# A change to a kernel

A Trainium2 kernel in Tile for eight cores. Each change is traced through the code before it is run; then its result is given, and at the end why.

## The inputs

From the reference program:

~~~python
D_MODEL = 1024
BATCH = 1
SEQ = 1024
DEPTH = 1
DEC_BATCH = 1
DEC_SEQ = 2048
PAST_LEN = 128
FOURIER_GROUPS = 4
FOURIER_GROUP_DIM = 128
FOURIER_WIDTH = FOURIER_GROUPS * FOURIER_GROUP_DIM
N_HEADS = 8
N_KV_HEADS = 2
HEAD_DIM = 64
ATTN_WIDTH = N_HEADS * HEAD_DIM
KV_WIDTH = N_KV_HEADS * HEAD_DIM
WINDOW = 128
BLOCK = 128
N_BUCKETS = 32
MAX_DISTANCE = 128
MIX_WIDTH = FOURIER_WIDTH + ATTN_WIDTH
IN_WIDTH = FOURIER_WIDTH + ATTN_WIDTH + 2 * KV_WIDTH
N_EXPERTS = 16
CAPACITY_FACTOR = 2
D_EXPERT = 1024
EPS = 1e-6
kernel_name = "hybrid_fnet_swa_ec_encoder"
_drawn_inputs = setup_float32
def setup_float32(seed: int = 0) -> dict:
    key = jax.random.key(0)
    ks = jax.random.split(key, 16)
    f32 = jnp.float32
    nrm = lambda k, shape, scale: jax.random.normal(k, shape, f32) * scale
    return {
        "x_prompt": nrm(ks[0], (BATCH, SEQ, D_MODEL), 1.0),
        "x_sample": nrm(ks[1], (DEC_BATCH, DEC_SEQ, D_MODEL), 1.0),
        "w_in": nrm(ks[2], (DEPTH, D_MODEL, IN_WIDTH), D_MODEL ** -0.5),
        "w_fourier": nrm(ks[3], (DEPTH, FOURIER_GROUPS, FOURIER_GROUP_DIM, FOURIER_GROUP_DIM), FOURIER_GROUP_DIM ** -0.5),
        "attn_sink": nrm(ks[4], (DEPTH, N_HEADS), 0.5),
        "rel_bias": nrm(ks[5], (N_BUCKETS, N_HEADS), 0.1),
        "w_out": nrm(ks[6], (DEPTH, MIX_WIDTH, D_MODEL), MIX_WIDTH ** -0.5),
        "norm_mix": 1.0 + nrm(ks[7], (DEPTH, D_MODEL), 0.02),
        "norm_ffn": 1.0 + nrm(ks[8], (DEPTH, D_MODEL), 0.02),
        "w_router": nrm(ks[9], (DEPTH, D_MODEL, N_EXPERTS), D_MODEL ** -0.5),
        "w_gate": nrm(ks[10], (DEPTH, N_EXPERTS, D_MODEL, D_EXPERT), D_MODEL ** -0.5),
        "w_up": nrm(ks[11], (DEPTH, N_EXPERTS, D_MODEL, D_EXPERT), D_MODEL ** -0.5),
        "w_down": nrm(ks[12], (DEPTH, N_EXPERTS, D_EXPERT, D_MODEL), D_EXPERT ** -0.5),
        "norm_final": 1.0 + nrm(ks[13], (D_MODEL,), 0.02),
    }
def setup_float32(seed=0):
    import zlib
    import numpy as np
    out = dict(_drawn_inputs(seed))
    spreads = {}
    factors = {'attn_sink': 8.0,
     'rel_bias': 5.646,
     'norm_mix': 4.055,
     'norm_ffn': 3.86,
     'norm_final': 2.745}
    for name, (base, spread) in spreads.items():
        noise = np.random.default_rng([zlib.crc32(name.encode()), seed]).standard_normal(out[name].shape)
        drawn = base * np.exp(spread * noise) if base else spread * noise
        out[name] = __import__('jax').numpy.asarray(drawn.astype(out[name].dtype))
    for name, factor in factors.items():
        out[name] = (out[name] * factor).astype(out[name].dtype)
    return out
def setup_inputs():
    return {k: jnp.asarray(v).astype(jnp.bfloat16) for k, v in setup_float32(0).items()}
~~~

## The kernel

This version passes the check below. Parts that the changes do not touch are left out, as marked.

~~~python
import ml_dtypes
import numpy as np
import concourse.bass as bass
from concourse import mybir
BF = mybir.dt.bfloat16
F16 = mybir.dt.float16
F32 = mybir.dt.float32
U32 = mybir.dt.uint32
AF = mybir.ActivationFunctionType
ALU = mybir.AluOpType
AX = mybir.AxisListType
EPS = 1e-6
NEG = -1e30
GROUPS = [list(range(8))]
KM = 15
NIT = 6
SLO = -101.0
SHI = 0.5
def input_shard_spec():
    e = (None, ("core_a", "core_b", "hbm"), None, None)
    return {"w_gate": e, "w_up": e, "w_down": e}
def t5_bucket(rel):
# ... lines 23 to 27 left out
def make_consts():
# ... lines 29 to 44 left out
    R, q = p // 16, p % 16
# ... lines 46 to 57 left out
    oh = np.zeros((33, 512), np.float32)
    oh[t5_bucket(rel), np.arange(512)] = 1
# ... lines 60 to 66 left out
    c["iota"] = np.tile(np.arange(256), (128, 1)).astype(np.float16)
# ... lines 68 to 86 left out
    for it in range(NIT):
# ... lines 88 to 90 left out
def kernel(tc, ins, outs):
    nc = tc.nc
    C = make_consts()
    K = {n: nc.inline_tensor(a, name="cst_" + n) for n, a in C.items()}
    pid = nc.partition_id()
    xp, xs = ins["x_prompt"][0], ins["x_sample"][0]
    Hd = [nc.dram_tensor("h_p", [1024, 1024], F16), nc.dram_tensor("h_s", [2048, 1024], F16)]
    Pd = [[nc.dram_tensor("p_p", [1024, 1024], BF)],
          [nc.dram_tensor("p_s0", [2048, 512], BF), nc.dram_tensor("p_s1", [2048, 512], BF)]]
    bd = nc.dram_tensor("bias_d", [8, 512], BF)
# ... lines 101 to 103 left out
    cp = ctx.enter_context(tc.sbuf_pool(name="cst", bufs=1))
    pb = ctx.enter_context(tc.sbuf_pool(name="mid", bufs=1))
    wg0 = ctx.enter_context(tc.sbuf_pool(name="wg0", bufs=1))
    psp = ctx.enter_context(tc.psum_pool(name="ps", bufs=8))
    def ps(shape, dt=F32):
        return psp.tile(shape, dt, tag="bank", name="bank")
    alt = [0]
    def evac(out, in_, eng=None):
        alt[0] += 1
        e = eng or ("v" if alt[0] % 2 else "s")
        if e == "v":
            return nc.vector.tensor_copy(out, in_)
        return nc.scalar.copy(out, in_)
    pacm = tc.sbuf_pool(name="ph1", bufs=1)
    pa = pacm.__enter__()
    def cload(pool, name, shape, dt, src=None, eng=None):
        t = pool.tile(shape, dt, name="c_" + name)
        (eng or nc.sync).dma_start(out=t[:], in_=K[name][:, :] if src is None else src)
        return t
    XS = [pa.tile([128, 8, 128], BF, name="XSp"), pa.tile([128, 8, 256], BF, name="XSs")]
    XC = [pa.tile([128, 8, 384], BF, name="XCp"), pa.tile([128, 8, 512], BF, name="XCs")]
    WI = pa.tile([128, 8, 1280], BF, name="WI")
    WG = WI[:].bitcast(F16)
    wi = ins["w_in"][0].rearrange("(k p) n -> p k n", p=128)
    def tload(dst, src):
        nc.sync.dma_start_transpose(out=dst, in_=src)
    tload(XS[0][:], xp.rearrange("(n s) d -> s n d", s=8)[bass.ds(pid, 1)].rearrange("o n d -> (o n) d"))
    for j in range(3):
        tload(XC[0][:, :, j * 128:(j + 1) * 128], xp[bass.ds(((pid + 7 + j) % 8) * 128, 128), :])
    gm = pa.tile([128, 8], BF, name="gm")
    nc.scalar.dma_start(out=gm[:], in_=ins["norm_mix"][0].rearrange("(k p) -> p k", p=128))
    RB = pa.tile([33, 8], BF, name="RB")
    nc.vector.memset(RB[32:33, :], NEG)
    nc.scalar.dma_start(out=RB[0:32, :], in_=ins["rel_bias"][:, :])
    oneh = cload(pa, "oneh", [33, 512], F16, eng=nc.scalar)
    for k in range(8):
        nc.sync.dma_start(out=WI[:, k, :], in_=wi[:, k, :])
    flip = cload(pa, "flip", [128, 128], F16, eng=nc.scalar)
    dft = cload(pa, "dft", [128, 256], F16, eng=nc.scalar)
    WF = pa.tile([128, 4, 128], BF, name="WF")
    nc.scalar.dma_start(out=WF[:], in_=ins["w_fourier"][0].rearrange("g c d -> c g d"))
    TW = pa.tile([128, 3, 3, 128], F16, name="TW")
    nc.sync.dma_start(out=TW[:], in_=K["tw"][bass.ds(pid * 128, 128), :].rearrange("p (t k n) -> p t k n", t=3, k=3))
    ident = cload(cp, "ident", [128, 128], F16, eng=nc.scalar)
    edge = cload(cp, "edge", [128, 4, 128], BF, src=K["edge"][bass.ds(pid * 128, 128), :].rearrange("p (v j) -> p v j", v=4))
    sink = cp.tile([128, 8], BF, name="sink")
    nc.scalar.dma_start(out=sink[:], in_=ins["attn_sink"][:, :].to_broadcast([128, 8]))
    for i in range(2):
        tload(XS[1][:, :, i * 128:(i + 1) * 128], xs.rearrange("(n s i) d -> i s n d", s=8, i=2)[i, bass.ds(pid, 1)].rearrange("o n d -> (o n) d"))
    for j in range(4):
        tload(XC[1][:, :, j * 128:(j + 1) * 128], xs[bass.ds(((pid * 2 + 15 + j) % 16) * 128, 128), :])
    d2 = cload(cp, "d2", [128, 512], F16)
    WO = pb.tile([128, 8, 1024], BF, name="WO", tag="big")
    nc.sync.dma_start(out=WO[:], in_=ins["w_out"][0].rearrange("(k p) n -> p k n", p=128))
    XR = cp.tile([128, 3, 1024], BF, name="XR")
    nc.sync.dma_start(out=XR[:, 0, :], in_=xp.rearrange("(h S q) d -> S h q d", h=8, S=8)[bass.ds(pid, 1)])
    for i in range(2):
        nc.sync.dma_start(out=XR[:, 1 + i, :], in_=xs.rearrange("(h i S q) d -> i S h q d", h=8, i=2, S=8)[i, bass.ds(pid, 1)])
    GF = cp.tile([128, 1024], BF, name="GF")
    nc.scalar.dma_start(out=GF[:], in_=ins["norm_ffn"][:, :].to_broadcast([128, 1024]))
    WR = cp.tile([128, 8, 16], BF, name="WR")
    nc.scalar.dma_start(out=WR[:], in_=ins["w_router"][0].rearrange("(k p) e -> p k e", p=128))
    pfx = cload(cp, "pfx", [128, 512], F16, eng=nc.scalar)
    steps = cload(cp, "steps", [128, NIT * 2 * KM], F32, eng=nc.scalar)
    iota = cload(cp, "iota", [128, 256], F16, eng=nc.scalar)
    val = cload(cp, "val", [128, 2 * 24 * 4], F16, eng=nc.scalar)
    scan = cload(cp, "scan", [128, 96], F32, eng=nc.scalar)
    GL = cp.tile([128, 1024], BF, name="GL")
    nc.scalar.dma_start(out=GL[:], in_=ins["norm_final"][:].unsqueeze(0).to_broadcast([128, 1024]))
    W = {}
    chain = []
    def bulk(out, in_):
        i = nc.sync.dma_start(out=out, in_=in_)
        if len(chain) >= 2:
            tc.add_manual_dep(i.ins, chain[-2].ins.name, mybir.DependencyInfo(mybir.DependencyClass.Sync, mybir.DependencyReason.DATA), reason="bulk loads in pairs")
        chain.append(i)
    def wload(pool, n, e):
        t = pool.tile([128, 8, 1024], BF, name=f"{n}{e}")
        src = ins["w_" + n][0, e].rearrange("(k p) n -> p k n", p=128)
        for c in range(0, 8, 2):
            bulk(t[:, c:c + 2, :], src[:, c:c + 2, :])
        W[n, e] = t
    wload(wg0, "gate", 0)
    Z = pa.tile([128, 512], BF, name="Z")
    nc.gpsimd.memset(Z[:], 0.0)
    for D, n in ((Pd[0][0], 16), (Pd[1][0], 16), (Pd[1][1], 16)):
        for c in range(0, 128, 32):
            bulk(D[:, :].flatten().rearrange("(p j f) -> p j f", p=128, j=n)[c:c + 32], Z[c:c + 32].unsqueeze(1).to_broadcast([32, n, 512]))
    epst = cp.tile([128, 1], F32, name="epst")
    nc.vector.memset(epst[:], EPS)
    onesb = pa.tile([128, 128], BF, name="onesb")
    nc.vector.memset(onesb[:], 1.0)
    gmf = pa.tile([128, 8], F32, name="gmf")
    nc.vector.tensor_copy(gmf[:], gm[:])
    sinkf = cp.tile([128, 8], F32, name="sinkf")
    nc.vector.tensor_scalar(sinkf[:], sink[:], -1.0, None, ALU.mult)
    pt = ps([8, 512])
    nc.tensor.matmul(pt[:], lhsT=RB[:, :], rhs=oneh[:, :], start=True, stop=True)
    bsb = pa.tile([8, 512], BF, name="bsb")
    nc.vector.tensor_copy(bsb[:], pt[:])
    nc.scalar.dma_start(out=bd[:, :], in_=bsb[:])
    B1 = pb.tile([128, 8, 384], BF, name="B1", tag="g6", bufs=2)
    src = bd[:, :]
    BQ = pa.tile([128, 8, 384], BF, name="BQ", tag="SQ", bufs=2)
    nc.scalar.dma_start(out=BQ[:], in_=bass.AP(tensor=src.tensor, offset=src.offset, ap=[[1, 128], [512, 8], [1, 384]]))
    CW = pa.tile([128, 4, 256], F16, name="CW")
    RBC = {}
    RTC = {}
    def stats(nm, X, n, tok):
        pt = ps([128, n])
        nt = n // 128
        if tok:
            pt2 = ps([128, 2 * nt])
        for kh in range(2):
            SQ = pa.tile([128, 4, n], BF, name="SQ" + nm, tag="SQ", bufs=2)
            nc.vector.tensor_tensor(SQ[:, 0:2], X[:, 4 * kh:4 * kh + 2], X[:, 4 * kh:4 * kh + 2], ALU.mult)
            nc.scalar.activation(SQ[:, 2:4], X[:, 4 * kh + 2:4 * kh + 4], AF.Square)
            for k in range(4):
                nc.tensor.matmul(pt[:], lhsT=onesb[:], rhs=SQ[:, k, :], start=kh == 0 and k == 0, stop=kh == 1 and k == 3)
            if tok:
                for t in range(nt):
                    for k in range(4):
                        nc.tensor.matmul(pt2[:, kh * nt + t:kh * nt + t + 1], lhsT=SQ[:, k, t * 128:(t + 1) * 128], rhs=onesb[:, 0:1], start=k == 0, stop=k == 3)
        r = pa.tile([128, n], F32, name="rb" + nm)
        nc.scalar.activation(r[:], pt[:], AF.Ln, bias=epst[:], scale=1.0 / 1024)
        nc.scalar.activation(r[:], r[:], AF.Exp, scale=-0.5)
        RBC[nm] = r
        if tok:
            r = pa.tile([128, nt], F32, name="rt" + nm)
            nc.vector.tensor_copy(r[:], pt2[:, 0:nt])
            nc.vector.tensor_tensor(r[:], r[:], pt2[:, nt:2 * nt], ALU.add)
            nc.scalar.activation(r[:], r[:], AF.Ln, bias=epst[:], scale=1.0 / 1024)
            nc.scalar.activation(r[:], r[:], AF.Exp, scale=-0.5)
            RTC[nm] = r
    stats("s0", XS[0], 128, False)
    stats("c0", XC[0], 384, True)
    for k in range(8):
# ... lines 241 to 245 left out
        pt = ps([128, 512])
# ... lines 247 to 249 left out
        pt = ps([128, 384])
        nc.tensor.matmul(pt[:], lhsT=flip[:], rhs=BQ[:, h, :], start=True, stop=True)
        evac(B1[:, h, :], pt[:])
    Y = pb.tile([128, 3, 2, 512], F16, name="Y", tag="g6", bufs=2)
    def fourier(seq):
        n = 128 * (1 + seq)
        zfT = pa.tile([128, 4, n], F16, name=f"zfT{seq}")
# ... lines 257 to 261 left out
        for t in range(seq, 1 + 2 * seq):
            l = t - seq
            UV = pa.tile([128, 2, 4, 128], F16, name="UV", tag="UV", bufs=2)
# ... lines 265 to 281 left out
    def qkv(seq):
        nq, nk = (128, 384) if seq == 0 else (256, 512)
        X, rb, rt = XC[seq], RBC[f"c{seq}"], RTC[f"c{seq}"]
        qT[seq] = pb.tile([128, 4, nq], F16, name=f"qT{seq}", tag="g4", bufs=4)
        KV = pb.tile([128, 3, nk], F16, name=f"KV{seq}", tag="g4", bufs=4)
        kT[seq] = (KV[:, 0, :], KV[:, 2, :])
        V[seq] = KV[:, 1, :].rearrange("p (t d) -> p t d", d=128)
        pt = ps([128, nk])
        for k in range(8):
            nc.tensor.matmul(pt[:], lhsT=WG[:, k, 1024:1152], rhs=X[:, k, :], start=k == 0, stop=k == 7)
        nc.vector.tensor_tensor(kT[seq][0], pt[:], rb[:], ALU.mult)
        nc.scalar.copy(KV[0:64, 2, :], KV[64:128, 0, :])
        nc.scalar.copy(KV[64:128, 2, :], KV[0:64, 0, :])
        for m in range(4):
            pt = ps([128, nq])
            for k in range(8):
                nc.tensor.matmul(pt[:], lhsT=WG[:, k, 512 + m * 128:640 + m * 128], rhs=X[:, k, 128:128 + nq], start=k == 0, stop=k == 7)
            nc.vector.scalar_tensor_tensor(qT[seq][:, m, :], pt[:], 0.125, rb[:, 128:128 + nq], ALU.mult, ALU.mult)
        for t in range(nk // 128):
            pt = ps([128, 128])
            for k in range(8):
                nc.tensor.matmul(pt[:], lhsT=X[:, k, t * 128:(t + 1) * 128], rhs=WG[:, k, 1152:1280], start=k == 0, stop=k == 7)
            nc.scalar.activation(V[seq][:, t, :], pt[:], AF.Copy, scale=rt[:, t:t + 1])
    A = [pb.tile([128, 1, 8, 64], F16, name="Ap"), pb.tile([128, 2, 8, 64], F16, name="As")]
    def attend(seq):
        heads = [(b, h) for b in range(1 + seq) for h in range(8)]
        st = {}
        blk = {}
        def score(i):
            b, h = heads[i]
            if h == 0:
                nm = cp.tile([128, 8], F32, name="nm", tag="nm", bufs=2)
                den = cp.tile([128, 8], F32, name="den", tag="den", bufs=2)
                blk[b] = (nm, den)
            nm, den = blk[b]
            m, par, s = h // 2, h % 2, h // 4
            rows = slice(64 * par, 64 * par + 64)
            ed = {(0, 0): [(0, 0), (1, 256)], (1, 0): [(2, 0)], (1, 1): [(3, 256)]}[seq, b]
            sp = ps([128, 384])
            nc.tensor.matmul(sp[:], lhsT=qT[seq][rows, m, b * 128:(b + 1) * 128], rhs=kT[seq][s ^ par][rows, b * 128:b * 128 + 384], start=True, stop=False)
            for j, (v, c) in enumerate(ed):
                nc.tensor.matmul(sp[:, c:c + 128], lhsT=ident[:], rhs=edge[:, v, :], start=False, stop=j == len(ed) - 1)
            tt = pb.tile([128, 384], F32, name="tt", tag="tt", bufs=3)
            nc.vector.tensor_tensor_reduce(tt[:], sp[:], B1[:, h, :], -1.0, sinkf[:, h:h + 1], ALU.add, ALU.min, accum_out=nm[:, h:h + 1])
            P = pb.tile([128, 384], F16, name="P", tag="P", bufs=4)
            nc.scalar.activation(P[:], tt[:], AF.Exp, bias=nm[:, h:h + 1], scale=-1.0, accum_out=den[:, h:h + 1])
            st[i] = P
        def apply(i):
            b, h = heads[i]
            s = h // 4
            P = st.pop(i)
            tp = ps([128, 3, 128], F16)
            for j in range(3):
                nc.tensor.transpose(tp[:, j, :], P[:, j * 128:(j + 1) * 128], ident[:])
            PT = pb.tile([128, 3, 128], F16, name="PT", tag="PT", bufs=3)
            evac(PT[:], tp[:], "s" if h % 8 in (1, 4, 6) else "v")
            if h == 0:
                blk[b, "o"] = ps([128, 8, 64])
            op = blk[b, "o"]
            for j in range(3):
                nc.tensor.matmul(op[:, h, :], lhsT=PT[:, j, :], rhs=V[seq][:, b + j, s * 64:s * 64 + 64], start=j == 0, stop=j == 2)
            if h == 7:
                nm, den = blk[b]
                ex = cp.tile([128, 8], F32, name="ex", tag="ex", bufs=2)
                nc.vector.tensor_tensor(ex[:], nm[:], sinkf[:], ALU.subtract)
                nc.scalar.activation(ex[:], ex[:], AF.Exp)
                nc.vector.tensor_tensor(den[:], den[:], ex[:], ALU.add)
                nc.vector.reciprocal(den[:], den[:])
                nc.vector.tensor_tensor(A[seq][:, b], op[:], den[:].unsqueeze(2).to_broadcast([128, 8, 64]), ALU.mult)
        LAG = 3
        for i in range(len(heads) + LAG):
            if i < len(heads):
                score(i)
            if i >= LAG:
                apply(i - LAG)
    YR = {}
    AR = {}
    def send(seq):
        if seq == 0:
            YR[0] = pb.tile([128, 1024], F16, name="YRp")
            AR[0] = pb.tile([128, 512], F16, name="ARp")
        else:
            YR[1] = pb.tile([128, 2, 1024], F16, name="YRs", tag="g4", bufs=4)
            AR[1] = pb.tile([128, 1024], F16, name="ARs")
        with tc.collective(replica_groups=GROUPS, shared_outs=[YR[seq][:], AR[seq][:]], sems=2, stream=f"s{seq}") as cc:
            s0, s1 = cc.sems
            i0 = 0
            if seq == 0:
                i0 += cc.remote_dma_broadcast_einops(YR[0][:], Y[:, 0].rearrange("p r f -> p (r f)"), remote_sem=s0, rearrange="R (S q) f -> S (R q) f")
            else:
                for i in range(2):
                    i0 += cc.remote_dma_broadcast_einops(YR[1][64 * i:64 * i + 64], Y[:, 1 + i].rearrange("p r f -> p (r f)"), remote_sem=s0, rearrange="R (S G q) f -> S (R q) G f", sizes={"G": 2})
            i1 = cc.remote_dma_broadcast_einops(AR[seq][:], A[seq][:].rearrange("p t h d -> p (t h d)"), remote_sem=s1, rearrange="R (S q) f -> S (R q) f")
            cc.wait_inc(s0, i0, acquire=[YR[seq][:]])
            cc.wait_inc(s1, i1, acquire=[AR[seq][:]])
    X1 = cp.tile([128, 3, 1024], F32, name="X1")
    SL = cp.tile([128, 3, 16], F32, name="SL")
    ssx = cp.tile([128, 3], F32, name="ssx")
    RS = [cp.tile([128, 8, 1, 2], F32, name="RSp"), cp.tile([128, 8, 2, 2], F32, name="RSs")]
    H2 = {}
    def rstd_of(ss, out):
        nc.scalar.activation(out, ss, AF.Ln, bias=epst[:], scale=1.0 / 1024)
        nc.scalar.activation(out, out, AF.Exp, scale=-0.5)
    def mid(seq):
        nt = 1 + seq
        N = 128 * nt
        MT = pb.tile([128, 8, N], F16, name="MT", tag="MT")
        for m in range(4):
            pt = ps([128, N])
            for G in range(nt):
# ... lines 392 to 399 left out
                for r in range(2):
                    nc.tensor.matmul(o, lhsT=ys[r], rhs=ds[r], start=r == 0, stop=r == 1)
            evac(MT[:, m, :], pt[:])
        for i in range(nt):
            t = seq + i
            pt = ps([128, 4, 128], F16)
            for k in range(4):
                nc.tensor.transpose(pt[:, k, :], AR[seq][:, i * 512 + k * 128:i * 512 + (k + 1) * 128], ident[:])
            evac(MT[:, 4:8, i * 128:(i + 1) * 128], pt[:])
            for n in range(2):
                pt = ps([128, 512])
                for k in range(8):
                    nc.tensor.matmul(pt[:], lhsT=MT[:, k, i * 128:(i + 1) * 128], rhs=WO[:, k, n * 512:(n + 1) * 512], start=k == 0, stop=k == 7)
                nc.vector.tensor_tensor(X1[:, t, n * 512:(n + 1) * 512], pt[:], XR[:, t, n * 512:(n + 1) * 512], ALU.add)
            junk = pb.tile([128, 1024], BF, name="junk_s", tag="junk")
            nc.scalar.activation(junk[:], X1[:, t, :], AF.Square, accum_out=ssx[:, t:t + 1])
            rs = cp.tile([128, 1], F32, name="rsx", tag="rsx", bufs=2)
            rstd_of(ssx[:, t:t + 1], rs[:])
            H2[t] = cp.tile([128, 1024], F16, name="H2", tag="H2", bufs=2)
            nc.vector.scalar_tensor_tensor(H2[t][:], X1[:, t, :], rs[:], GF[:], ALU.mult, ALU.mult)
            pt = ps([128, 8, 128], F16)
            for k in range(8):
                nc.tensor.transpose(pt[:, k, :], H2[t][:, k * 128:(k + 1) * 128], ident[:])
            hT = pb.tile([128, 8, 128], F16, name="h2T", tag="h2T", bufs=2)
            evac(hT[:, 0:4], pt[:, 0:4], "s")
            evac(hT[:, 4:8], pt[:, 4:8], "v")
            lg = ps([128, 16])
            for k in range(8):
                nc.tensor.matmul(lg[:], lhsT=hT[:, k, :], rhs=WR[:, k, :], start=k == 0, stop=k == 7)
            mx = cp.tile([128, 1], F32, name="lmx", tag="lmx", bufs=2)
            nc.vector.reduce_max(mx[:], lg[:], axis=AX.X)
            sh = cp.tile([128, 16], F32, name="lsh", tag="lsh", bufs=2)
            nc.vector.tensor_scalar(sh[:], lg[:], mx[:], None, ALU.subtract)
            e = cp.tile([128, 16], F32, name="lex", tag="lex", bufs=2)
            sm = cp.tile([128, 1], F32, name="lsm", tag="lsm", bufs=2)
            nc.scalar.activation(e[:], sh[:], AF.Exp, accum_out=sm[:])
            nc.scalar.activation(sm[:], sm[:], AF.Ln)
            nc.vector.tensor_scalar(SL[:, t, :], sh[:], sm[:], -100.0, ALU.subtract, ALU.max)
        with tc.collective(replica_groups=GROUPS, shared_outs=[Hd[seq][:, :], RS[seq][:]], sems=2, stream=f"s{seq}") as cc:
            s0, s1 = cc.sems
            inc0 = cc.remote_dma_broadcast_einops(RS[seq][:], SL[:, seq:seq + nt, :].rearrange("p t (S e) -> p t S e", S=8), remote_sem=s0, rearrange="R p t S e -> S p R t e")
            inc1 = 0
            for i in range(nt):
                o = Hd[seq][:, :].rearrange("(r t p) f -> t r p f", r=8, t=nt)[i]
                inc1 += cc.remote_dma_broadcast_einops(o, H2[seq + i][:], remote_sem=s1, repeat="R p f -> S R p f")
            cc.wait_inc(s0, inc0, acquire=[RS[seq][:]])
            cc.wait_inc(s1, inc1, acquire=[Hd[seq][:, :]])
    GT, IX = {}, {}
    p3 = cp
    def topk(seq):
        nt = 1 + seq
        ncol = 8 * nt
        cap = 128 * nt
        n = f"{seq}"
        s = p3.tile([128, 2, ncol], F32, name="s" + n)
        nc.vector.tensor_copy(s[:].rearrange("p e (t r) -> p e t r", t=nt), RS[seq][:].rearrange("p r t e -> p e t r"))
        lo = p3.tile([128, 2], F32, name="lo" + n)
        nc.vector.memset(lo[:], SLO)
        hi = p3.tile([128, 2], F32, name="hi" + n)
        for it in range(NIT):
            T = p3.tile([128, 2, KM], F32, name="T", tag="T", bufs=2)
            nc.vector.tensor_tensor(T[:], steps[:, it * 2 * KM:(it + 1) * 2 * KM].rearrange("p (e m) -> p e m", e=2), lo[:].unsqueeze(2).to_broadcast([128, 2, KM]), ALU.add)
            M = p3.tile([128, 2, KM, ncol], F16, name="M", tag="M", bufs=1)
            nc.vector.tensor_tensor(M[:], s[:].unsqueeze(2).to_broadcast([128, 2, KM, ncol]), T[:].unsqueeze(3).to_broadcast([128, 2, KM, ncol]), ALU.is_ge)
            pt = ps([128, 2 * KM, ncol])
            nc.tensor.matmul(pt[:].rearrange("p a b -> p (a b)"), lhsT=pfx[:, 384:512], rhs=M[:].rearrange("p e m c -> p (e m c)"), start=True, stop=True)
            cnt = p3.tile([128, 2, KM], F32, name="cnt", tag="cnt", bufs=2)
            nc.vector.tensor_reduce(cnt[:].rearrange("p e m -> p (e m)"), pt[:], axis=AX.X, op=ALU.add)
            nc.vector.tensor_scalar(cnt[:], cnt[:], cap - 0.5, None, ALU.is_ge)
            mst = p3.tile([128, 2], F32, name="mst", tag="mst", bufs=2)
# ... lines 470 to 473 left out
        sel = p3.tile([128, 2, 2, ncol], F16, name="sel" + n)
        inc = p3.tile([128, 2, 2, ncol], F32, name="inc" + n)
        ge = p3.tile([128, 2, ncol], F32, name="ge" + n)
# ... lines 477 to 481 left out
        exc = p3.tile([128, 2, 2, ncol], F16, name="exc" + n)
        nc.vector.tensor_tensor(exc[:], inc[:], sel[:], ALU.subtract)
        tot = p3.tile([128, 4], F16, name="tot" + n)
        nc.vector.tensor_copy(tot[:], inc[:].rearrange("p a e c -> p (a e) c")[:, :, ncol - 1])
        pt = ps([128, 4 * ncol + 4])
        nc.tensor.matmul(pt[:, 4 * ncol:4 * ncol + 4], lhsT=pfx[:, 384:512], rhs=tot[:], start=True, stop=True)
        pv = pt[:, 0:4 * ncol].rearrange("p (a c) -> p a c", a=4)
        nc.tensor.matmul(pv, lhsT=pfx[:, 128:256], rhs=exc[:].rearrange("p a e c -> p (a e) c"), start=True, stop=False)
        nc.tensor.matmul(pv, lhsT=pfx[:, 256:384], rhs=sel[:].rearrange("p a e c -> p (a e) c"), start=False, stop=False)
        nc.tensor.matmul(pv, lhsT=pfx[:, 0:128], rhs=tot[:].unsqueeze(2).to_broadcast([128, 4, ncol]), start=False, stop=True)
        pos = p3.tile([128, 4 * ncol + 4], F32, name="pos" + n)
        nc.vector.tensor_copy(pos[:], pt[:])
        pg = pos[:, 0:2 * ncol].rearrange("p (e c) -> p e c", e=2)
# ... lines 495 to 501 left out
        nc.vector.tensor_tensor(pe, pe, ge[:], ALU.add)
        v0 = 0 if seq == 0 else 64
        vt = val[:, v0:v0 + 8 * ncol].rearrange("p (e c v) -> p e c v", e=2, v=4)
        gx = p3.tile([128, 2, ncol], F32, name="gx" + n)
        nc.scalar.activation(gx[:], s[:], AF.Exp)
        nc.vector.tensor_copy(vt[:, :, :, 2], gx[:])
        nc.vector.tensor_tensor(vt[:, :, :, 3], gx[:], vt[:, :, :, 2], ALU.subtract)
        for e in range(2):
            pts = [ps([128, 4]) for _ in range(nt)]
            for c in range(ncol):
                oh = p3.tile([128, cap], F16, name="oh", tag="oh", bufs=3)
                nc.vector.tensor_scalar(oh[:], iota[:, 0:cap], pe[:, e, c:c + 1], None, ALU.is_equal)
                for q in range(nt):
                    nc.tensor.matmul(pts[q][:], lhsT=oh[:, q * 128:(q + 1) * 128], rhs=vt[:, e, c, :], start=c == 0, stop=c == ncol - 1)
            for q in range(nt):
                g4 = p3.tile([128, 4], F32, name=f"g4_{seq}{e}{q}")
                nc.vector.tensor_copy(g4[:], pts[q][:])
                ix = p3.tile([128, 1], U32, name=f"ix_{seq}{e}{q}")
                nc.vector.scalar_tensor_tensor(ix[:], g4[:, 0:1], 128.0, g4[:, 1:2], ALU.mult, ALU.add)
                gt = p3.tile([128, 1], F32, name=f"gt_{seq}{e}{q}")
                nc.vector.tensor_tensor(gt[:], g4[:, 2:3], g4[:, 3:4], ALU.add)
                IX[seq, e, q] = ix
                GT[seq, e, q] = gt
    HT = {}
    def gateup(seq, e):
        nt = 1 + seq
        N = 128 * nt
        xT = pb.tile([128, 8, N], F16, name="xT", tag="g4", bufs=4)
        for q in range(nt):
            xe = pb.tile([128, 1024], F16, name="xe", tag="g6", bufs=2)
            nc.gpsimd.indirect_dma_start(out=xe[:], out_offset=None, in_=Hd[seq][:, :], in_offset=bass.IndirectOffsetOnAxis(ap=IX[seq, e, q][:, 0:1], axis=0))
            pt = ps([128, 8, 128], F16)
            for k in range(8):
                nc.tensor.transpose(pt[:, k, :], xe[:, k * 128:(k + 1) * 128], ident[:])
            evac(xT[:, 0:4, q * 128:(q + 1) * 128], pt[:, 0:4], "s")
            evac(xT[:, 4:8, q * 128:(q + 1) * 128], pt[:, 4:8], "v")
        hT = pb.tile([128, 8, N], BF, name="hidT", tag="g4", bufs=4)
        for f in range(8):
            pg = ps([128, N])
            for k in range(8):
                nc.tensor.matmul(pg[:], lhsT=W["gate", e][:, k, f * 128:(f + 1) * 128], rhs=xT[:, k, :], start=k == 0, stop=k == 7)
            pu = ps([128, N])
            for k in range(8):
                nc.tensor.matmul(pu[:], lhsT=W["up", e][:, k, f * 128:(f + 1) * 128], rhs=xT[:, k, :], start=k == 0, stop=k == 7)
            sg = pb.tile([128, N], F32, name="sg", tag="tt", bufs=3)
            nc.scalar.activation(sg[:], pg[:], AF.Silu)
            nc.vector.tensor_tensor(hT[:, f, :], sg[:], pu[:], ALU.mult)
        HT[seq, e] = hT
    def down(seq, e, half):
        w = 1024 if seq == 0 else 512
        for q in range(1 + seq):
            if seq == 0:
                ye = pb.tile([128, w], BF, name="ye", tag="junk")
            else:
                ye = pb.tile([128, w], BF, name="ye", tag="P", bufs=4)
            for n in range(w // 512):
                pt = ps([128, 512])
                c = half * 512 + n * 512
                for f in range(8):
                    nc.tensor.matmul(pt[:], lhsT=HT[seq, e][:, f, q * 128:(q + 1) * 128], rhs=W["down", e][:, f, c:c + 512], start=f == 0, stop=f == 7)
                nc.scalar.activation(ye[:, n * 512:n * 512 + 256], pt[:, 0:256], AF.Copy, scale=GT[seq, e, q][:])
                nc.vector.tensor_scalar(ye[:, n * 512 + 256:(n + 1) * 512], pt[:, 256:512], GT[seq, e, q][:], None, ALU.mult)
            nc.gpsimd.indirect_dma_start(out=Pd[seq][half][:, :], out_offset=bass.IndirectOffsetOnAxis(ap=IX[seq, e, q][:, 0:1], axis=0), in_=ye[:], in_offset=None, compute_op=ALU.add)
    def combine(seq, half, pool, tag):
        nt = 1 + seq
        w = 1024 // nt
        MO = pool.tile([128, nt, 8, w], BF, name="MO", tag=tag)
        D = Pd[seq][half][:, :]
        with tc.collective(replica_groups=GROUPS, shared_outs=[MO[:]], sems=nt, stream=f"s{seq}") as cc:
            inc = []
            for t in range(nt):
                if seq == 0:
                    inc.append(cc.remote_dma_broadcast_einops(MO[:, t], D, remote_sem=cc.sems[t], rearrange="R (S p) f -> S p R f"))
                else:
                    inc.append(cc.remote_dma_broadcast_einops(MO[:, t], D.rearrange("(S t p) f -> t S p f", S=8, t=nt)[t], remote_sem=cc.sems[t], rearrange="R S p f -> S p R f"))
            for t in range(nt):
                cc.wait_inc(cc.sems[t], inc[t], acquire=[MO[:, t]])
        for t in range(nt):
            for n in range(w // 512):
                pt = ps([128, 512])
                for r in range(8):
                    nc.tensor.matmul(pt[:], lhsT=ident[:], rhs=MO[:, t, r, n * 512:(n + 1) * 512], start=r == 0, stop=r == 7)
                c = half * 512 + n * 512
                nc.vector.tensor_tensor(X1[:, seq + t, c:c + 512], X1[:, seq + t, c:c + 512], pt[:], ALU.add)
    ssf = cp.tile([128, 3], F32, name="ssf")
    def output(seq, pools):
        for t in range(seq, 1 + 2 * seq):
            junk = pb.tile([128, 1024], BF, name="junk3", tag="junk")
            nc.scalar.activation(junk[:], X1[:, t, :], AF.Square, accum_out=ssf[:, t:t + 1])
            rs = cp.tile([128, 1], F32, name="rsf", tag="rsx", bufs=2)
            rstd_of(ssf[:, t:t + 1], rs[:])
            FO = cp.tile([128, 1024], BF, name="FO", tag="H2", bufs=2)
            nc.vector.scalar_tensor_tensor(FO[:], X1[:, t, :], rs[:], GL[:], ALU.mult, ALU.mult)
            pool, tag = pools[t - seq]
            F = pool.tile([128, 8, 1024], BF, name="F", tag=tag)
            with tc.collective(replica_groups=GROUPS, shared_outs=[F[:]], sems=1, stream=f"s{seq}") as cc:
                inc = cc.remote_dma_broadcast_einops(F[:], FO[:], remote_sem=cc.sems[0], repeat="R p f -> S p R f")
                cc.wait_inc(cc.sems[0], inc, acquire=[F[:]])
            for r in range(8):
                if seq == 0:
                    o = outs[0][0].rearrange("(h S q) d -> S h q d", h=8, S=8)[r]
                else:
                    o = outs[1][0].rearrange("(h i S q) d -> i S h q d", h=8, i=2, S=8)[t - 1, r]
                nc.sync.dma_start(out=o, in_=F[:, r, :])
    fourier(0)
    qkv(0)
    attend(0)
    send(0)
    stats("s1", XS[1], 256, False)
    stats("c1", XC[1], 512, True)
    fourier(1)
    qkv(1)
    pacm.__exit__(None, None, None)
    pw = ctx.enter_context(tc.sbuf_pool(name="pw", bufs=1, reuse_waits="tile"))
    wload(pw, "up", 0)
    wload(pw, "down", 0)
    for n in ("gate", "up", "down"):
        wload(pw, n, 1)
    mid(0)
    topk(0)
    attend(1)
    send(1)
    mid(1)
    topk(1)
    for e in range(2):
        gateup(0, e)
        down(0, e, 0)
    combine(0, 0, pb, "big")
    output(0, [(pb, "big")])
    gateup(1, 0)
    gateup(1, 1)
    down(1, 0, 0)
    down(1, 1, 0)
    combine(1, 0, pw, "gate1")
    down(1, 0, 1)
    down(1, 1, 1)
    combine(1, 1, pw, "up0")
    output(1, [(wg0, "gate0"), (pw, "up1")])
    ctx.close()
~~~

## The check

Each version is built for the chip and then run in the instruction-level simulator with its race detector on. The run must end, and the outputs must be finite and agree with the reference within bounds. A version can fail by a data race, a semaphore race, a deadlock, NaN or inf, wrong values, a read of memory that it has not written, or a refusal by the build. The simulator fills memory that was never written with NaN and refuses most reads of bytes that still belong to an earlier tile. Tile gives a tile its slot at its first write; tiles of one tag take their slots in the order in which the code first writes them, while other ready work may be reordered; a deadlock over slots is found when the kernel is built.

## Change 1, to the kernel above

~~~diff
--- before.py
+++ after.py
@@ -130,14 +130,15 @@
     tload(XS[0][:], xp.rearrange("(n s) d -> s n d", s=8)[bass.ds(pid, 1)].rearrange("o n d -> (o n) d"))
     for j in range(3):
         tload(XC[0][:, :, j * 128:(j + 1) * 128], xp[bass.ds(((pid + 7 + j) % 8) * 128, 128), :])
+    nc.scalar.preload_act_table_set("natural_log_exp_and_others")
+    RB = pa.tile([33, 8], BF, name="RB")
+    nc.vector.memset(RB[32:33, :], NEG)
+    nc.gpsimd.dma_start(out=RB[0:32, :], in_=ins["rel_bias"][:, :])
+    oneh = cload(pa, "oneh", [33, 512], F16, eng=nc.gpsimd)
     gm = pa.tile([128, 8], BF, name="gm")
     nc.scalar.dma_start(out=gm[:], in_=ins["norm_mix"][0].rearrange("(k p) -> p k", p=128))
-    RB = pa.tile([33, 8], BF, name="RB")
-    nc.vector.memset(RB[32:33, :], NEG)
-    nc.scalar.dma_start(out=RB[0:32, :], in_=ins["rel_bias"][:, :])
-    oneh = cload(pa, "oneh", [33, 512], F16, eng=nc.scalar)
     for k in range(8):
-        nc.sync.dma_start(out=WI[:, k, :], in_=wi[:, k, :])
+        (nc.scalar if k % 2 else nc.sync).dma_start(out=WI[:, k, :], in_=wi[:, k, :])
     flip = cload(pa, "flip", [128, 128], F16, eng=nc.scalar)
     dft = cload(pa, "dft", [128, 256], F16, eng=nc.scalar)
     WF = pa.tile([128, 4, 128], BF, name="WF")
@@ -145,9 +146,9 @@
     TW = pa.tile([128, 3, 3, 128], F16, name="TW")
     nc.sync.dma_start(out=TW[:], in_=K["tw"][bass.ds(pid * 128, 128), :].rearrange("p (t k n) -> p t k n", t=3, k=3))
     ident = cload(cp, "ident", [128, 128], F16, eng=nc.scalar)
-    edge = cload(cp, "edge", [128, 4, 128], BF, src=K["edge"][bass.ds(pid * 128, 128), :].rearrange("p (v j) -> p v j", v=4))
+    edge = cload(cp, "edge", [128, 4, 128], BF, eng=nc.gpsimd, src=K["edge"][bass.ds(pid * 128, 128), :].rearrange("p (v j) -> p v j", v=4))
     sink = cp.tile([128, 8], BF, name="sink")
-    nc.scalar.dma_start(out=sink[:], in_=ins["attn_sink"][:, :].to_broadcast([128, 8]))
+    nc.gpsimd.dma_start(out=sink[:], in_=ins["attn_sink"][:, :].to_broadcast([128, 8]))
     for i in range(2):
         tload(XS[1][:, :, i * 128:(i + 1) * 128], xs.rearrange("(n s i) d -> i s n d", s=8, i=2)[i, bass.ds(pid, 1)].rearrange("o n d -> (o n) d"))
     for j in range(4):
@@ -160,16 +161,16 @@
     for i in range(2):
         nc.sync.dma_start(out=XR[:, 1 + i, :], in_=xs.rearrange("(h i S q) d -> i S h q d", h=8, i=2, S=8)[i, bass.ds(pid, 1)])
     GF = cp.tile([128, 1024], BF, name="GF")
-    nc.scalar.dma_start(out=GF[:], in_=ins["norm_ffn"][:, :].to_broadcast([128, 1024]))
+    nc.sync.dma_start(out=GF[:], in_=ins["norm_ffn"][:, :].to_broadcast([128, 1024]))
     WR = cp.tile([128, 8, 16], BF, name="WR")
-    nc.scalar.dma_start(out=WR[:], in_=ins["w_router"][0].rearrange("(k p) e -> p k e", p=128))
-    pfx = cload(cp, "pfx", [128, 512], F16, eng=nc.scalar)
-    steps = cload(cp, "steps", [128, NIT * 2 * KM], F32, eng=nc.scalar)
-    iota = cload(cp, "iota", [128, 256], F16, eng=nc.scalar)
-    val = cload(cp, "val", [128, 2 * 24 * 4], F16, eng=nc.scalar)
-    scan = cload(cp, "scan", [128, 96], F32, eng=nc.scalar)
+    nc.sync.dma_start(out=WR[:], in_=ins["w_router"][0].rearrange("(k p) e -> p k e", p=128))
+    pfx = cload(cp, "pfx", [128, 512], F16, eng=nc.sync)
+    steps = cload(cp, "steps", [128, NIT * 2 * KM], F32, eng=nc.sync)
+    iota = cload(cp, "iota", [128, 256], F16, eng=nc.sync)
+    val = cload(cp, "val", [128, 2 * 24 * 4], F16, eng=nc.sync)
+    scan = cload(cp, "scan", [128, 96], F32, eng=nc.sync)
     GL = cp.tile([128, 1024], BF, name="GL")
-    nc.scalar.dma_start(out=GL[:], in_=ins["norm_final"][:].unsqueeze(0).to_broadcast([128, 1024]))
+    nc.sync.dma_start(out=GL[:], in_=ins["norm_final"][:].unsqueeze(0).to_broadcast([128, 1024]))
     W = {}
     chain = []
     def bulk(out, in_):
@@ -192,7 +193,7 @@
     epst = cp.tile([128, 1], F32, name="epst")
     nc.vector.memset(epst[:], EPS)
     onesb = pa.tile([128, 128], BF, name="onesb")
-    nc.vector.memset(onesb[:], 1.0)
+    nc.vector.memset(onesb[:], 1.0 / 1024)
     gmf = pa.tile([128, 8], F32, name="gmf")
     nc.vector.tensor_copy(gmf[:], gm[:])
     sinkf = cp.tile([128, 8], F32, name="sinkf")
@@ -201,11 +202,11 @@
     nc.tensor.matmul(pt[:], lhsT=RB[:, :], rhs=oneh[:, :], start=True, stop=True)
     bsb = pa.tile([8, 512], BF, name="bsb")
     nc.vector.tensor_copy(bsb[:], pt[:])
-    nc.scalar.dma_start(out=bd[:, :], in_=bsb[:])
+    nc.gpsimd.dma_start(out=bd[:, :], in_=bsb[:])
     B1 = pb.tile([128, 8, 384], BF, name="B1", tag="g6", bufs=2)
     src = bd[:, :]
     BQ = pa.tile([128, 8, 384], BF, name="BQ", tag="SQ", bufs=2)
-    nc.scalar.dma_start(out=BQ[:], in_=bass.AP(tensor=src.tensor, offset=src.offset, ap=[[1, 128], [512, 8], [1, 384]]))
+    nc.gpsimd.dma_start(out=BQ[:], in_=bass.AP(tensor=src.tensor, offset=src.offset, ap=[[1, 128], [512, 8], [1, 384]]))
     CW = pa.tile([128, 4, 256], F16, name="CW")
     RBC = {}
     RTC = {}
@@ -225,14 +226,14 @@
                     for k in range(4):
                         nc.tensor.matmul(pt2[:, kh * nt + t:kh * nt + t + 1], lhsT=SQ[:, k, t * 128:(t + 1) * 128], rhs=onesb[:, 0:1], start=k == 0, stop=k == 3)
         r = pa.tile([128, n], F32, name="rb" + nm)
-        nc.scalar.activation(r[:], pt[:], AF.Ln, bias=epst[:], scale=1.0 / 1024)
+        nc.scalar.activation(r[:], pt[:], AF.Ln, bias=epst[:])
         nc.scalar.activation(r[:], r[:], AF.Exp, scale=-0.5)
         RBC[nm] = r
         if tok:
             r = pa.tile([128, nt], F32, name="rt" + nm)
             nc.vector.tensor_copy(r[:], pt2[:, 0:nt])
             nc.vector.tensor_tensor(r[:], r[:], pt2[:, nt:2 * nt], ALU.add)
-            nc.scalar.activation(r[:], r[:], AF.Ln, bias=epst[:], scale=1.0 / 1024)
+            nc.scalar.activation(r[:], r[:], AF.Ln, bias=epst[:])
             nc.scalar.activation(r[:], r[:], AF.Exp, scale=-0.5)
             RTC[nm] = r
     stats("s0", XS[0], 128, False)
@@ -354,6 +355,7 @@
                 score(i)
             if i >= LAG:
                 apply(i - LAG)
+            yield
     YR = {}
     AR = {}
     def send(seq):
@@ -375,13 +377,13 @@
             cc.wait_inc(s0, i0, acquire=[YR[seq][:]])
             cc.wait_inc(s1, i1, acquire=[AR[seq][:]])
     X1 = cp.tile([128, 3, 1024], F32, name="X1")
-    SL = cp.tile([128, 3, 16], F32, name="SL")
-    ssx = cp.tile([128, 3], F32, name="ssx")
-    RS = [cp.tile([128, 8, 1, 2], F32, name="RSp"), cp.tile([128, 8, 2, 2], F32, name="RSs")]
+    SL = cp.tile([128, 3, 2, 16], F32, name="SL")
+    ssx = cp.tile([128, 3, 2], F32, name="ssx")
+    RS = [cp.tile([128, 8, 2, 2], F32, name="RSp"), cp.tile([128, 8, 4, 2], F32, name="RSs")]
     H2 = {}
     def rstd_of(ss, out):
-        nc.scalar.activation(out, ss, AF.Ln, bias=epst[:], scale=1.0 / 1024)
-        nc.scalar.activation(out, out, AF.Exp, scale=-0.5)
+        nc.gpsimd.tensor_scalar(out, ss, 1.0 / 1024, EPS, ALU.mult, ALU.add)
+        nc.gpsimd.tensor_scalar(out, out, -0.5, 1.0, ALU.pow, ALU.mult)
     def mid(seq):
         nt = 1 + seq
         N = 128 * nt
@@ -400,29 +402,43 @@
                 for r in range(2):
                     nc.tensor.matmul(o, lhsT=ys[r], rhs=ds[r], start=r == 0, stop=r == 1)
             evac(MT[:, m, :], pt[:])
+        yield
         for i in range(nt):
             t = seq + i
             pt = ps([128, 4, 128], F16)
             for k in range(4):
                 nc.tensor.transpose(pt[:, k, :], AR[seq][:, i * 512 + k * 128:i * 512 + (k + 1) * 128], ident[:])
             evac(MT[:, 4:8, i * 128:(i + 1) * 128], pt[:])
+        yield
+        for i in range(nt):
+            t = seq + i
             for n in range(2):
                 pt = ps([128, 512])
                 for k in range(8):
                     nc.tensor.matmul(pt[:], lhsT=MT[:, k, i * 128:(i + 1) * 128], rhs=WO[:, k, n * 512:(n + 1) * 512], start=k == 0, stop=k == 7)
                 nc.vector.tensor_tensor(X1[:, t, n * 512:(n + 1) * 512], pt[:], XR[:, t, n * 512:(n + 1) * 512], ALU.add)
-            junk = pb.tile([128, 1024], BF, name="junk_s", tag="junk")
-            nc.scalar.activation(junk[:], X1[:, t, :], AF.Square, accum_out=ssx[:, t:t + 1])
+                junk = pb.tile([128, 512], BF, name="junk_s", tag="junk")
+                nc.scalar.activation(junk[:], X1[:, t, n * 512:(n + 1) * 512], AF.Square, accum_out=ssx[:, t, n:n + 1])
             rs = cp.tile([128, 1], F32, name="rsx", tag="rsx", bufs=2)
-            rstd_of(ssx[:, t:t + 1], rs[:])
+            nc.vector.tensor_tensor(rs[:], ssx[:, t, 0:1], ssx[:, t, 1:2], ALU.add)
+            rstd_of(rs[:], rs[:])
             H2[t] = cp.tile([128, 1024], F16, name="H2", tag="H2", bufs=2)
             nc.vector.scalar_tensor_tensor(H2[t][:], X1[:, t, :], rs[:], GF[:], ALU.mult, ALU.mult)
+            yield
+        hTs = []
+        for i in range(nt):
+            t = seq + i
             pt = ps([128, 8, 128], F16)
             for k in range(8):
                 nc.tensor.transpose(pt[:, k, :], H2[t][:, k * 128:(k + 1) * 128], ident[:])
             hT = pb.tile([128, 8, 128], F16, name="h2T", tag="h2T", bufs=2)
             evac(hT[:, 0:4], pt[:, 0:4], "s")
             evac(hT[:, 4:8], pt[:, 4:8], "v")
+            hTs.append(hT)
+            yield
+        for i in range(nt):
+            t = seq + i
+            hT = hTs[i]
             lg = ps([128, 16])
             for k in range(8):
                 nc.tensor.matmul(lg[:], lhsT=hT[:, k, :], rhs=WR[:, k, :], start=k == 0, stop=k == 7)
@@ -433,17 +449,21 @@
             e = cp.tile([128, 16], F32, name="lex", tag="lex", bufs=2)
             sm = cp.tile([128, 1], F32, name="lsm", tag="lsm", bufs=2)
             nc.scalar.activation(e[:], sh[:], AF.Exp, accum_out=sm[:])
-            nc.scalar.activation(sm[:], sm[:], AF.Ln)
-            nc.vector.tensor_scalar(SL[:, t, :], sh[:], sm[:], -100.0, ALU.subtract, ALU.max)
+            ls = cp.tile([128, 1], F32, name="lls", tag="lls", bufs=2)
+            nc.scalar.activation(ls[:], sm[:], AF.Ln)
+            nc.vector.reciprocal(sm[:], sm[:])
+            nc.vector.tensor_scalar(SL[:, t, 1, :], e[:], sm[:], None, ALU.mult)
+            nc.vector.tensor_scalar(SL[:, t, 0, :], sh[:], ls[:], -100.0, ALU.subtract, ALU.max)
         with tc.collective(replica_groups=GROUPS, shared_outs=[Hd[seq][:, :], RS[seq][:]], sems=2, stream=f"s{seq}") as cc:
             s0, s1 = cc.sems
-            inc0 = cc.remote_dma_broadcast_einops(RS[seq][:], SL[:, seq:seq + nt, :].rearrange("p t (S e) -> p t S e", S=8), remote_sem=s0, rearrange="R p t S e -> S p R t e")
+            inc0 = cc.remote_dma_broadcast_einops(RS[seq][:], SL[:, seq:seq + nt].rearrange("p t v (S e) -> p (t v) S e", S=8), remote_sem=s0, rearrange="R p t S e -> S p R t e")
             inc1 = 0
             for i in range(nt):
                 o = Hd[seq][:, :].rearrange("(r t p) f -> t r p f", r=8, t=nt)[i]
                 inc1 += cc.remote_dma_broadcast_einops(o, H2[seq + i][:], remote_sem=s1, repeat="R p f -> S R p f")
             cc.wait_inc(s0, inc0, acquire=[RS[seq][:]])
             cc.wait_inc(s1, inc1, acquire=[Hd[seq][:, :]])
+        yield
     GT, IX = {}, {}
     p3 = cp
     def topk(seq):
@@ -452,7 +472,7 @@
         cap = 128 * nt
         n = f"{seq}"
         s = p3.tile([128, 2, ncol], F32, name="s" + n)
-        nc.vector.tensor_copy(s[:].rearrange("p e (t r) -> p e t r", t=nt), RS[seq][:].rearrange("p r t e -> p e t r"))
+        nc.vector.tensor_copy(s[:].rearrange("p e (t r) -> p e t r", t=nt), RS[seq][:].rearrange("p r (t v) e -> p e t r v", v=2)[:, :, :, :, 0])
         lo = p3.tile([128, 2], F32, name="lo" + n)
         nc.vector.memset(lo[:], SLO)
         hi = p3.tile([128, 2], F32, name="hi" + n)
@@ -461,6 +481,7 @@
             nc.vector.tensor_tensor(T[:], steps[:, it * 2 * KM:(it + 1) * 2 * KM].rearrange("p (e m) -> p e m", e=2), lo[:].unsqueeze(2).to_broadcast([128, 2, KM]), ALU.add)
             M = p3.tile([128, 2, KM, ncol], F16, name="M", tag="M", bufs=1)
             nc.vector.tensor_tensor(M[:], s[:].unsqueeze(2).to_broadcast([128, 2, KM, ncol]), T[:].unsqueeze(3).to_broadcast([128, 2, KM, ncol]), ALU.is_ge)
+            yield
             pt = ps([128, 2 * KM, ncol])
             nc.tensor.matmul(pt[:].rearrange("p a b -> p (a b)"), lhsT=pfx[:, 384:512], rhs=M[:].rearrange("p e m c -> p (e m c)"), start=True, stop=True)
             cnt = p3.tile([128, 2, KM], F32, name="cnt", tag="cnt", bufs=2)
@@ -483,6 +504,7 @@
         nc.vector.tensor_tensor(exc[:], inc[:], sel[:], ALU.subtract)
         tot = p3.tile([128, 4], F16, name="tot" + n)
         nc.vector.tensor_copy(tot[:], inc[:].rearrange("p a e c -> p (a e) c")[:, :, ncol - 1])
+        yield
         pt = ps([128, 4 * ncol + 4])
         nc.tensor.matmul(pt[:, 4 * ncol:4 * ncol + 4], lhsT=pfx[:, 384:512], rhs=tot[:], start=True, stop=True)
         pv = pt[:, 0:4 * ncol].rearrange("p (a c) -> p a c", a=4)
@@ -503,16 +525,19 @@
         v0 = 0 if seq == 0 else 64
         vt = val[:, v0:v0 + 8 * ncol].rearrange("p (e c v) -> p e c v", e=2, v=4)
         gx = p3.tile([128, 2, ncol], F32, name="gx" + n)
-        nc.scalar.activation(gx[:], s[:], AF.Exp)
+        nc.vector.tensor_copy(gx[:].rearrange("p e (t r) -> p e t r", t=nt), RS[seq][:].rearrange("p r (t v) e -> p e t r v", v=2)[:, :, :, :, 1])
         nc.vector.tensor_copy(vt[:, :, :, 2], gx[:])
         nc.vector.tensor_tensor(vt[:, :, :, 3], gx[:], vt[:, :, :, 2], ALU.subtract)
+        yield
         for e in range(2):
             pts = [ps([128, 4]) for _ in range(nt)]
             for c in range(ncol):
-                oh = p3.tile([128, cap], F16, name="oh", tag="oh", bufs=3)
-                nc.vector.tensor_scalar(oh[:], iota[:, 0:cap], pe[:, e, c:c + 1], None, ALU.is_equal)
+                oh = p3.tile([128, cap], F16, name="oh", tag="oh", bufs=4)
+                (nc.gpsimd if c % 4 == 2 else nc.vector).tensor_scalar(oh[:], iota[:, 0:cap], pe[:, e, c:c + 1], None if c % 4 != 2 else 0.0, ALU.is_equal, ALU.bypass if c % 4 != 2 else ALU.add)
                 for q in range(nt):
                     nc.tensor.matmul(pts[q][:], lhsT=oh[:, q * 128:(q + 1) * 128], rhs=vt[:, e, c, :], start=c == 0, stop=c == ncol - 1)
+                if c % 4 == 3:
+                    yield
             for q in range(nt):
                 g4 = p3.tile([128, 4], F32, name=f"g4_{seq}{e}{q}")
                 nc.vector.tensor_copy(g4[:], pts[q][:])
@@ -523,19 +548,31 @@
                 IX[seq, e, q] = ix
                 GT[seq, e, q] = gt
     HT = {}
+    XT = {}
+    def gather(seq, e):
+        for q in range(1 + seq):
+            xe = pb.tile([128, 1024], F16, name="xe", tag="g6", bufs=2)
+            nc.gpsimd.indirect_dma_start(out=xe[:], out_offset=None, in_=Hd[seq][:, :], in_offset=bass.IndirectOffsetOnAxis(ap=IX[seq, e, q][:, 0:1], axis=0))
+            XT[seq, e, q] = xe
     def gateup(seq, e):
         nt = 1 + seq
         N = 128 * nt
         xT = pb.tile([128, 8, N], F16, name="xT", tag="g4", bufs=4)
         for q in range(nt):
-            xe = pb.tile([128, 1024], F16, name="xe", tag="g6", bufs=2)
-            nc.gpsimd.indirect_dma_start(out=xe[:], out_offset=None, in_=Hd[seq][:, :], in_offset=bass.IndirectOffsetOnAxis(ap=IX[seq, e, q][:, 0:1], axis=0))
+            xe = XT[seq, e, q]
             pt = ps([128, 8, 128], F16)
             for k in range(8):
                 nc.tensor.transpose(pt[:, k, :], xe[:, k * 128:(k + 1) * 128], ident[:])
             evac(xT[:, 0:4, q * 128:(q + 1) * 128], pt[:, 0:4], "s")
             evac(xT[:, 4:8, q * 128:(q + 1) * 128], pt[:, 4:8], "v")
         hT = pb.tile([128, 8, N], BF, name="hidT", tag="g4", bufs=4)
+        pend = []
+        def act(f, pg, pu):
+            sg = pb.tile([128, N], F32, name="sg", tag="tt", bufs=3)
+            nc.scalar.activation(sg[:], pg[:], AF.Silu)
+            nc.vector.tensor_tensor(hT[:, f, :], sg[:], pu[:], ALU.mult)
+        HT[seq, e] = hT
+        yield
         for f in range(8):
             pg = ps([128, N])
             for k in range(8):
@@ -543,10 +580,8 @@
             pu = ps([128, N])
             for k in range(8):
                 nc.tensor.matmul(pu[:], lhsT=W["up", e][:, k, f * 128:(f + 1) * 128], rhs=xT[:, k, :], start=k == 0, stop=k == 7)
-            sg = pb.tile([128, N], F32, name="sg", tag="tt", bufs=3)
-            nc.scalar.activation(sg[:], pg[:], AF.Silu)
-            nc.vector.tensor_tensor(hT[:, f, :], sg[:], pu[:], ALU.mult)
-        HT[seq, e] = hT
+            act(f, pg, pu)
+            yield
     def down(seq, e, half):
         w = 1024 if seq == 0 else 512
         for q in range(1 + seq):
@@ -562,6 +597,7 @@
                 nc.scalar.activation(ye[:, n * 512:n * 512 + 256], pt[:, 0:256], AF.Copy, scale=GT[seq, e, q][:])
                 nc.vector.tensor_scalar(ye[:, n * 512 + 256:(n + 1) * 512], pt[:, 256:512], GT[seq, e, q][:], None, ALU.mult)
             nc.gpsimd.indirect_dma_start(out=Pd[seq][half][:, :], out_offset=bass.IndirectOffsetOnAxis(ap=IX[seq, e, q][:, 0:1], axis=0), in_=ye[:], in_offset=None, compute_op=ALU.add)
+            yield
     def combine(seq, half, pool, tag):
         nt = 1 + seq
         w = 1024 // nt
@@ -603,9 +639,28 @@
                 else:
                     o = outs[1][0].rearrange("(h i S q) d -> i S h q d", h=8, i=2, S=8)[t - 1, r]
                 nc.sync.dma_start(out=o, in_=F[:, r, :])
+    def run(g, n=None):
+        c = 0
+        while n is None or c < n:
+            try:
+                next(g)
+            except StopIteration:
+                return False
+            c += 1
+        return True
+    def weave(*gs):
+        live = [[g, a, 0.0] for g, a in gs]
+        while live:
+            for it in list(live):
+                it[2] += it[1]
+                while it[2] >= 1:
+                    it[2] -= 1
+                    if not run(it[0], 1):
+                        live.remove(it)
+                        break
     fourier(0)
     qkv(0)
-    attend(0)
+    run(attend(0))
     send(0)
     stats("s1", XS[1], 256, False)
     stats("c1", XC[1], 512, True)
@@ -617,24 +672,45 @@
     wload(pw, "down", 0)
     for n in ("gate", "up", "down"):
         wload(pw, n, 1)
-    mid(0)
-    topk(0)
-    attend(1)
-    send(1)
-    mid(1)
-    topk(1)
-    for e in range(2):
-        gateup(0, e)
-        down(0, e, 0)
-    combine(0, 0, pb, "big")
-    output(0, [(pb, "big")])
-    gateup(1, 0)
-    gateup(1, 1)
-    down(1, 0, 0)
-    down(1, 1, 0)
-    combine(1, 0, pw, "gate1")
-    down(1, 0, 1)
-    down(1, 1, 1)
-    combine(1, 1, pw, "up0")
-    output(1, [(wg0, "gate0"), (pw, "up1")])
+    ET = mybir.EngineType
+    with tc.manual_schedule(engines={ET.PE, ET.DVE, ET.Activation}):
+        at, mi, tk = attend(1), mid(0), topk(0)
+        run(at, 4)
+        run(mi, 3)
+        run(at, 6)
+        run(mi, 1)
+        run(at, 3)
+        run(mi)
+        run(at, 3)
+        run(at)
+        send(1)
+        run(tk)
+        for e in range(2):
+            gather(0, e)
+        mi, g0 = mid(1), gateup(0, 0)
+        run(mi, 4)
+        run(g0, 2)
+        run(mi, 2)
+        run(g0, 1)
+        run(mi)
+        g1, d0, d1 = gateup(0, 1), down(0, 0, 0), down(0, 1, 0)
+        def moe0():
+            yield from g0
+            yield from g1
+            yield from d0
+            yield from d1
+        weave((moe0(), 1.0), (topk(1), 1.0))
+        for e in range(2):
+            gather(1, e)
+        combine(0, 0, pb, "big")
+        run(gateup(1, 0))
+        run(gateup(1, 1))
+        output(0, [(pb, "big")])
+        run(down(1, 0, 0))
+        run(down(1, 1, 0))
+        combine(1, 0, pw, "gate1")
+        run(down(1, 0, 1))
+        run(down(1, 1, 1))
+        combine(1, 1, pw, "up0")
+        output(1, [(wg0, "gate0"), (pw, "up1")])
     ctx.close()
~~~

### Trace

1. Hunks, in order.
- Loads: ACT table preload added. `RB`, `oneh`, `edge`, `sink`, `bd` and `BQ` DMAs move to the gpsimd queue. Odd `WI` slices go to scalar. `GF`, `WR`, `pfx`, `steps`, `iota`, `val`, `scan` and `GL` go to sync.
- `stats`: `onesb` = 1/1024, and Ln loses its scale.
- `attend`, `mid`, `topk`, `gateup` and `down` become generators.
- `SL` and `ssx` gain an axis, and the third axis of `RS` doubles. `rstd_of` moves to gpsimd with pow. `junk_s` is halved. New tag "lls".
- `topk`: gates come from `RS` index 1. "oh" gets 4 bufs, and every fourth one-hot is on gpsimd.
- `gather` is split from `gateup` (tag "g6", 2 bufs).
- `run` and `weave` are added. The tail sits under `manual_schedule` for PE, DVE and Activation.

2. Loads. The `WI` slices are disjoint, so two queues do not matter. `bd` is written and then read by `BQ`, both on gpsimd. Is that ordered? The Trainium skill's DMA page says that queue position does not order a read after a write, so Tile's dependency on `bd` must do it. `bd` is one tracked tensor and both accesses name it, so the wait exists. None of the moved loads casts: `RB`, `edge` and `sink` are BF, `oneh` is F16. All `dma_start_transpose` calls stay on sync, one stream. `pid` comes from `nc.partition_id()`, not from one engine's object, so its use on gpsimd for `edge` is taken as legal.

3. `stats`. 1/1024 is a power of two, exact in BF. `pt` becomes the mean of squares. For tokens, each half of `pt2` carries 1/1024 and the two are added, which again gives the mean. `bias=epst[:]` stays. The printed lines read `onesb` only here; the fourier lines are left out.

4. `rstd_of`: (ss/1024 + EPS), then pow -0.5, times 1.0. The operands are [128,1] F32 in SBUF, so gpsimd touches no PSUM. The second instruction reads the same partitions that the first wrote, the same Q7 core, and Tile tracks it. In `mid`, DVE writes `rs` from `ssx[:, t, 0:1]` and `ssx[:, t, 1:2]`, both set by `accum_out` for n=0 and n=1. In `output`, `ssf` feeds it as before, unscaled.

5. Router data. `SL[:, t, 0, :]` takes the log-probability and `SL[:, t, 1, :]` takes e/sum. Ln reads `sm` into `ls`, then `reciprocal` overwrites `sm`; this write after read on one tile is tracked. For seq 1, `SL[:, 1:3]` is [128,2,2,16] and goes to p,(t v)=4,S=8,e=2. `RS[1]` is [128,8,4,2], matching `S p R t e`. For seq 0, (t v)=2 against [128,8,2,2]. `topk` unpacks `(t v)` with v=2 in the same order: index 0 goes to `s`, 1 to `gx`. Dropping exp of a score clamped at -100 alters only vanishing gates. `gx` is still split into high and low halves in `vt`.

6. One-hots. For c=0,1,3 DVE computes is_equal with bypass. For c=2 gpsimd computes is_equal and adds 0.0, the same 0/1. seq 0 has 8 columns, last c=7; seq 1 has 16, last c=15. `oh` for c=4 takes the slot of c=0, whose matmuls are traced earlier. The `pts` banks accumulate across yields; could woven matmuls clear their bits? Each `ps()` tile has its own bank while alive, so another `start` reaches another bank. At most two `pts` plus `pg`, `pu` and a transient are live, below 8.

7. Generators. `mid(0)` yields after Fourier, AR, X1, hT and the collective. `run(mi,3)` ends at X1, `run(mi,1)` does hT, and `run(mi)` finishes. `attend(1)` has 16+3=19 steps: 4+6+3+3, then the last 3, all before `send(1)`. For `mid(1)`, `run(mi,4)` covers two X1 trips, `run(mi,2)` fills both `hTs`, and the rest follows. `g0` is advanced 2, then 1, and `moe0` drains it. `weave` deletes an exhausted entry and breaks, so it ends. No generator is called without being run.

8. In-order engines against slots. "P": at trip i, P_{i-3} to P_i are live, 4 of 4, and `apply` frees the oldest. "H2": H2[2] reuses H2[0], whose readers belong to `mid(0)`. "h2T": two live in `mid(1)`, two bufs. "g4" order: qT0, KV0, qT1, KV1, YRs, xT00, hid00, xT01, hid01, then the seq 1 tiles. hid01 takes the YRs slot, last read in `mid(1)`, which has fully run. hid10 and hid11 take slots released inside `moe0`. "big": MO follows WO, last read in `mid(1)`; F follows MO.

9. "g6" is the sharp place. Order: B1, Y, xe00, xe01, then xe(1,0,0), xe(1,0,1), xe(1,1,0), xe(1,1,1) with two slots. xe00 and xe01 between them need the last `score(15)` and `send(1)`; both are traced before. xe(1,1,0) is traced before the transposes of `gateup(1,0)` that free its slot. Does this close a cycle? The blocked instruction is an indirect DMA on gpsimd, and `engines={ET.PE, ET.DVE, ET.Activation}` leaves gpsimd out, so later ready gpsimd work may pass it. PE runs `combine(0,0)`, then `gateup(1,0)`, which reads only xe(1,0,*). These free both slots, then xe(1,1,*) loads, before `gateup(1,1)` needs it. No edge runs back from `gateup(1,0)` to the blocked gather.

10. "junk" has one slot: `d1`'s `ye` waits for `d0`'s scatter on gpsimd, which needs `d0`'s copies, earlier in ACT and DVE order. That terminates.

11. Space after `pw` opens, in bytes per partition. Weights 6×16384 = 98304. `pb`: big 16384, g6 12288, g4 16384, A 3072, tt 4608, P 4096, PT 2304, YRp, ARp and ARs 5120, MT 4096, junk 2048, h2T 4096 = 74496. `cp`: from the printed tiles about 39000, or about 40000 with each small tile padded to 32. Total near 212800 against about 208 KiB. The growth here is about 960 (`oh` 512, `SL` 192, `RS` 192, "lls" 64). It fits on the printed lines, thinly; left-out `mid` and `topk` lines could hold further tiles and are not guessed at.

12. DRAM: gathers follow the `Hd` acquire in trace, and `IX` is complete when `weave` ends, before `gather(1, e)`. Scatters and combines keep their order per `Pd`.

13. Weighing. No certain fault was met. The riskiest new access is the early fill of xe(1,1,0) into a two-slot tag, closed by the engine set of `manual_schedule`, which leaves gpsimd free. Second is the thin space margin, which would show as a refusal. The forecast is that the version should pass.

Verdict before the run: it passes the check (chance of passing: 77 in 100).

### Result

The version was refused by the build.

~~~text
AssertionError: tensor_scalar on nc.gpsimd: op0=pow and op1=mult must each be one of bypass, add, subtract, mult, max, min, is_equal, is_gt, is_ge, is_le, is_lt, the Pool engine's TENSOR_SCALAR op set (neuron-cc: NCC_IXCG966 "Instruction engine check failed (Pool)"; a bit-vector op pair is a Vector-engine-only form there, NCC_IBIR766). not_equal and the bit-vector ops run on nc.vector.tensor_scalar; divide, pow, mod and abs_max on neither engine's tensor_scalar
~~~

## Trying a fix

The message refuses a `tensor_scalar` on gpsimd whose `op0` is pow and whose `op1` is mult: the Pool engine's TENSOR_SCALAR op set has mult but no pow. The only such call is the second line of `rstd_of`, which the change wrote as `nc.gpsimd.tensor_scalar(out, out, -0.5, 1.0, ALU.pow, ALU.mult)`. Both `mid` and `output` call it. The line before it uses mult and add, both listed, and is sound. The gpsimd one-hot in `topk` uses is_equal and add, also listed. Moving the call to `nc.vector` would not help, since the message says pow runs on neither engine's `tensor_scalar`. The repair has to supply the power -0.5 of mean plus EPS by other means. Ln followed by Exp with scale -0.5, which `stats` already uses, does that inside the shared helper and mends every caller.

~~~diff
--- before.py
+++ after.py
@@ -384,5 +384,6 @@
     def rstd_of(ss, out):
         nc.gpsimd.tensor_scalar(out, ss, 1.0 / 1024, EPS, ALU.mult, ALU.add)
-        nc.gpsimd.tensor_scalar(out, out, -0.5, 1.0, ALU.pow, ALU.mult)
+        nc.scalar.activation(out, out, AF.Ln)
+        nc.scalar.activation(out, out, AF.Exp, scale=-0.5)
     def mid(seq):
         nt = 1 + seq
~~~

The gpsimd line still forms ss/1024 + EPS, which is positive, and Ln then Exp give its power -0.5. No tile is added. The Activation order gains two instructions whose producers are traced earlier, so no cycle should arise. The refusal may have hidden a later one: the printed tiles total about 212800 bytes against about 208 KiB, and left-out lines may hold more. Slot order under `manual_schedule` is also untried, but traced through without a fault. Chance of passing: 72 in 100.

The patched version passed the check.

The run confirms that the refused operation was the only fault the check met; the patched version was not run on a chip. The patch cures the fault for the check: no `pow` is left, and the helper's first line stays on gpsimd. It gives up part of the change, since the power returns to the Activation engine as Ln and Exp. The printed lines show no other place to mend. The build also shows that the left-out lines leave enough space.

## Why change 1 failed

The rule is the build's own, stated in its message: each operation of a `tensor_scalar` must be one that the named engine offers, so shapes, memory and scheduling play no part. Before the change `rstd_of` issued only `nc.scalar.activation` with Ln and Exp, and so never met that test. It is first called when `mid(0)` is run, inside the `manual_schedule` block.

On a chip. The build refuses this version, so no program exists and nothing reaches a chip.

The trace in hindsight. Step 4 went wrong. It noted "then pow -0.5, times 1.0" and tested memory space, partitions and the dependency, but never whether `tensor_scalar` on gpsimd offers `pow`. The printed code gave a warning: the changed line is the only printed use of `ALU.pow`, on an engine that in the printed kernel ran only a memset and DMAs. Step 6 likewise accepted `is_equal` with `add` on gpsimd by its value alone, though that pair is legal. Step 13 ranked the early gather and the space margin as the risks, and so passed over the operation.

Step 8 lists the "g4" tiles in the order of their `tile()` calls: in `qkv` the write of `kT[seq][0]` comes before those of `qT[seq]`, so the order of first writes is KV0, qT0, KV1, qT1. Its conclusion that hid01 takes the YRs slot still holds.

Step 11's growth is right: `oh` 512, `SL` 192, `RS` 192 and "lls" 64 make 960, and at the 32-byte padding `ssx` needs no more. The smaller `junk_s` frees nothing, since `junk3` still sizes the tag. The near-limit total is partly an estimate, as `cp` was given only as about 40000. The patched version has the same tiles and built, so space was no second fault; nor were the slots that steps 8 to 10 weighed.

To carry over. When a change moves arithmetic to gpsimd, check each operation of each `tensor_scalar` there against the Pool engine's list; `pow` is not in it, and by the message `nc.vector.tensor_scalar` does not offer it either.
